# A change to a kernel

A Trainium2 kernel in Tile. Each change is traced through the code before it is run; then its result is given, and at the end why.

## The inputs

From the reference program:

~~~python
D_MODEL = 1024
BATCH = 1
SEQ = 2048
DEPTH = 1
CHUNK = 64
A_HEADS = 4
A_HEAD_DIM = 64
A_WIDTH = A_HEADS * A_HEAD_DIM
SGU_BLOCK = 128
B_WIDTH = 256
CONV_WIDTH = 31
C_HEADS = 8
C_HEAD_DIM = 64
C_WIDTH = C_HEADS * C_HEAD_DIM
DECAY_LORA = 64
ICLR_LORA = 64
MIX_WIDTH = A_WIDTH + B_WIDTH + C_WIDTH
PLE_DIM = 256
C_SHIFT_COLS = 3 * C_WIDTH + DECAY_LORA + ICLR_LORA
IN_COLS = 3 * A_WIDTH + 3 * B_WIDTH + C_SHIFT_COLS + C_WIDTH
RMS_EPS = 1e-6
LN_EPS = 1e-5
GN_EPS = 64e-5
DECAY_SCALE = math.exp(-0.5)
kernel_name = "hybrid_sgu_conformer_rwkv7_stream"
_drawn_inputs = setup_inputs
def setup_inputs(seed: int = 0) -> dict:
    key = jax.random.key(seed)
    ks = jax.random.split(key, 40)
    f32 = jnp.float32
    def nrm(k, shape, scale):
        return jax.random.normal(k, shape, f32) * scale
    def gain(k, shape):
        return 1.0 + 0.05 * jax.random.normal(k, shape, f32)
    L = DEPTH
    return {
        'x': nrm(ks[0], (BATCH, SEQ, D_MODEL), 1.0),
        'p': nrm(ks[1], (DEPTH, BATCH, SEQ, PLE_DIM), 1.0),
        'pre_norm_g': gain(ks[2], (L, D_MODEL)),
        'w_in': nrm(ks[3], (L, D_MODEL, IN_COLS), D_MODEL ** -0.5),
        'sgu_ln_g': gain(ks[4], (L, A_WIDTH)),
        'sgu_ln_b': nrm(ks[5], (L, A_WIDTH), 0.01),
        'sgu_w': nrm(ks[6], (L, A_HEADS, SGU_BLOCK, SGU_BLOCK), SGU_BLOCK ** -0.5),
        'sgu_b': 1.0 + nrm(ks[7], (L, A_HEADS, SGU_BLOCK), 0.1),
        'conv_w': nrm(ks[8], (L, CONV_WIDTH, B_WIDTH), CONV_WIDTH ** -0.5),
        'conv_b': nrm(ks[9], (L, B_WIDTH), 0.01),
        'conv_ln_g': gain(ks[10], (L, B_WIDTH)),
        'conv_ln_b': nrm(ks[11], (L, B_WIDTH), 0.01),
        'pw_w': nrm(ks[12], (L, B_WIDTH, B_WIDTH), B_WIDTH ** -0.5),
        'pw_b': nrm(ks[13], (L, B_WIDTH), 0.01),
        'shift_mu': jax.random.uniform(ks[14], (L, C_SHIFT_COLS), f32),
        'w0': nrm(ks[15], (L, C_WIDTH), 0.5),
        'w_up': nrm(ks[16], (L, DECAY_LORA, C_WIDTH), 0.5 * DECAY_LORA ** -0.5),
        'a0': nrm(ks[17], (L, C_WIDTH), 0.5),
        'a_up': nrm(ks[18], (L, ICLR_LORA, C_WIDTH), 0.5 * ICLR_LORA ** -0.5),
        'k_k': 0.85 + nrm(ks[19], (L, C_WIDTH), 0.05),
        'k_a': gain(ks[20], (L, C_WIDTH)),
        'r_k': nrm(ks[21], (L, C_HEADS, C_HEAD_DIM), 0.1),
        'lnx_g': gain(ks[22], (L, C_WIDTH)),
        'lnx_b': nrm(ks[23], (L, C_WIDTH), 0.01),
        'w_out': nrm(ks[24], (L, MIX_WIDTH, D_MODEL), MIX_WIDTH ** -0.5),
        'post_norm_g': gain(ks[25], (L, D_MODEL)),
        'ple_w': nrm(ks[26], (L, PLE_DIM, D_MODEL), PLE_DIM ** -0.5),
        'ple_gate_w': nrm(ks[27], (L, D_MODEL, D_MODEL), D_MODEL ** -0.5),
        'ple_gate_b': nrm(ks[28], (L, D_MODEL), 0.01),
    }
def setup_inputs(seed=0):
    import zlib
    import numpy as np
    out = dict(_drawn_inputs(seed))
    spreads = {}
    factors = {'sgu_ln_g': 4.287,
     'sgu_ln_b': 46.773,
     'conv_b': 8.0,
     'conv_ln_g': 4.609,
     'conv_ln_b': 59.558,
     'pw_b': 40.9,
     'k_k': 64.0,
     'lnx_b': 30.131,
     'ple_gate_b': 43.271,
     'sgu_b': 4.385,
     'w_up': 4.712,
     'k_a': 5.031,
     'lnx_g': 6.005}
    for name, (base, spread) in spreads.items():
        noise = np.random.default_rng([zlib.crc32(name.encode()), seed]).standard_normal(out[name].shape)
        drawn = base * np.exp(spread * noise) if base else spread * noise
        out[name] = __import__('jax').numpy.asarray(drawn.astype(out[name].dtype))
    for name, factor in factors.items():
        out[name] = (out[name] * factor).astype(out[name].dtype)
    return out
~~~

## The kernel

This version passes the check below. Parts that the changes do not touch are left out, as marked.

~~~python
import heapq
import math
from collections import defaultdict, deque
from contextlib import ExitStack
import concourse.bass as bass
import concourse.tile as tile
from concourse import mybir
from concourse.masks import make_identity
from concourse._compat import with_exitstack
F32 = mybir.dt.float32
F32R = mybir.dt.float32r
AF = mybir.ActivationFunctionType
ALU = mybir.AluOpType
AX = mybir.AxisListType
T = 2048
D = 1024
HT = 1024
DECAY = math.exp(-0.5)
RMS_EPS = 1e-6
LN_EPS = 1e-5
GN_EPS = 64e-5
# ... lines 22 to 28 stand in the diff
    nc = tc.nc
    sb = ctx.enter_context(tc.tile_pool(name="sb", bufs=1))
    psp = ctx.enter_context(tc.tile_pool(name="ps", bufs=1, space=bass.MemoryType.PSUM))
    dr = ctx.enter_context(tc.tile_pool(name="dr", bufs=1, space=bass.MemoryType.DRAM))
    ab_s = dr.tile([4, 128, T], F32, name="ab_s")
    ar_s = dr.tile([32, 128, 4, 128], F32, name="ar_s")
    bk_s = dr.tile([32, 128, 4, 2, 64], F32, name="bk_s")
    v_s = dr.tile([T, 2, 4, 64], F32, name="v_s")
    bo_s = dr.tile([4, 128, T], F32, name="bo_s")
    sg_s = dr.tile([4, 128, T], F32, name="sg_s")
    mx_s = dr.tile([T, D], F32, name="mx_s")
    uid = [0]
# ... lines 41 to 48 stand in the diff
        heap = []
        for i, g in enumerate(streams):
            heapq.heappush(heap, (next(g), i, g))
        while heap:
            t, i, g = heapq.heappop(heap)
            at(t)
            try:
                heapq.heappush(heap, (next(g), i, g))
            except StopIteration:
                pass
    def zps():
        return psp.tile([128, 1024], F32, tag="z", bufs=2, name=nm("z"))
    def mps(shape=(128, 512), tag="m"):
        return psp.tile(list(shape), F32, tag=tag, bufs=2, name=nm(tag))
    ident = sb.tile([128, 128], F32, name="ident")
    make_identity(nc, ident)
    ones64 = sb.tile([128, 128], F32, name="ones64")
# ... lines 66 to 68 left out
    onesm = sb.tile([128, 128], F32, name="onesm")
    nc.gpsimd.memset(onesm, 1.0 / 256.0)
    mask = sb.tile([128, 128], F32, name="mask")
    nc.gpsimd.memset(mask, 1.0)
    for lo in (0, 64):
        nc.gpsimd.affine_select(out=mask[lo:lo + 64, 0:64], in_=mask[lo:lo + 64, 0:64],
                                compare_op=ALU.is_gt, fill=0.0, base=0,
                                pattern=[[1, 64]], channel_multiplier=-1)
# ... lines 77 to 90 stand in the diff
        if dup == 0:
            nc.vector.tensor_copy(out=pick, in_=base)
        else:
            sel = sb.tile([128, 1], F32, name="sel")
            for q in range(4):
                nc.gpsimd.memset(sel[32 * q:32 * q + 32], 1.0)
# ... lines 97 to 107 stand in the diff
    vc = sb.tile([128, V_N], F32, name="vc")
    nc.scalar.copy(vc, vps)
    om = sb.tile([128, 17], F32, name="om")
    nc.vector.tensor_scalar(out=om[:, 0:13], in0=vc[:, V_MU:V_MU + 13], scalar1=-1.0, scalar2=1.0,
                            op0=ALU.mult, op1=ALU.add)
    nc.vector.tensor_scalar(out=om[:, 13:17], in0=vc[:, V_KA:V_KA + 4], scalar1=-1.0, scalar2=1.0,
                            op0=ALU.mult, op1=ALU.add)
    def col(i):
        return vc[:, i:i + 1]
    epsr = sb.tile([128, 3], F32, name="epsr")
# ... lines 118 to 136 stand in the diff
    cps = mps((128, 2, 128))
    for hd in range(4):
        ct, lo = hd // 2, 64 * (hd % 2)
        nc.tensor.matmul(cps[lo:lo + 64, ct, :], lhsT=lnb[:, hd * 64:hd * 64 + 64], rhs=swt[:, hd, :],
                         start=True, stop=False)
        nc.tensor.matmul(cps[lo:lo + 64, ct, :], lhsT=one1, rhs=sbr[:, hd * 128:hd * 128 + 128],
                         start=False, stop=True)
    nc.vector.tensor_copy(out=cmat, in_=cps)
    zl = sb.tile([128, 13], F32, name="zl")
    halo = sb.tile([128, 2, 30], F32, name="halo")
    nc.gpsimd.memset(halo, 0.0)
    pc = sb.tile([128, 32, 4], F32, name="pc")
    def rstd(dst, src, scale, eps_col, n):
# ... lines 150 to 162 stand in the diff
        rstd(rs, ssq, 1.0 / D, 0, 4)
        for i in range(4):
            nc.vector.tensor_scalar(out=xt[i], in0=xt[i], scalar1=rs[:, i:i + 1], scalar2=None, op0=ALU.mult)
        for k in range(8):
            tp = mps()
            for i in range(4):
                nc.tensor.transpose(tp[:, i * 128:(i + 1) * 128], xt[i][:, k * 128:(k + 1) * 128], ident)
            nc.scalar.activation(h[:, 0, k, :], tp, AF.Identity, scale=col(V_PRE + k))
            nc.vector.scalar_tensor_tensor(out=h[:, 1, k, :], in0=tp, scalar=col(V_PRE + k),
# ... lines 172 to 180 stand in the diff
    def gemm(ws, hs):
        z = zps()
        for g in range(2):
            o = z[:, g * 512:(g + 1) * 512]
            n = 0
            for k in range(8):
                for a, b in ((0, 0), (0, 1), (1, 0)):
                    nc.tensor.matmul(o, lhsT=ws[a][:, k * 128:(k + 1) * 128], rhs=hs[g][:, b, k, :],
# ... lines 189 to 196 stand in the diff
        if half == 1:
            nc.vector.scalar_tensor_tensor(out=o[:, 0:1], in0=zl[:, j:j + 1], scalar=col(V_MU + j),
                                           in1=o[:, 0:1], op0=ALU.mult, op1=ALU.add)
        else:
            nc.scalar.copy(zl[:, j:j + 1], z[:, HT - 1:HT])
        return o
    def ch(t):
        return t.rearrange("p (c s) -> p c s", s=64)
# ... lines 205 to 215 left out
        for half in range(2):
# ... lines 217 to 220 left out
        for half in range(2):
            yield half * NG - 0.9
            H[half] = [build_h(2 * half), build_h(2 * half + 1)]
            for n, ct in enumerate(ORDER):
                yield half * NG + n
                Z[half, ct] = gemm(W[half, ct], H[half])
    def s_lora(half, st):
        b0 = half * NG
# ... lines 229 to 236 stand in the diff
    def s_conv(half, ct, st):
# ... lines 238 to 253 stand in the diff
        for i in range(1, 31):
            yield b0 + TG[6 + ct] + 1 + i * 0.6
            nc.vector.scalar_tensor_tensor(out=ac, in0=y[:, i:i + HT], scalar=col(V_CW + 2 * i + ct), in1=ac,
                                           op0=ALU.mult, op1=ALU.add)
    def s_prep(half, p, st):
        b0 = half * NG
# ... lines 260 to 267 stand in the diff
            nc.tensor.matmul(lp, lhsT=wup_t[0:64, p * 128:(p + 1) * 128], rhs=wa[0:64, g * 512:(g + 1) * 512],
                             start=True, stop=True)
            nc.scalar.activation(sw[:, 8 * g:8 * g + 8, 1:65], lp.rearrange("p (c s) -> p c s", s=64),
                                 AF.Sigmoid, bias=col(V_W0 + p))
            lp = mps(tag="c")
# ... lines 273 to 282 stand in the diff
        yield b0 + TG[12 + p] + 0.1
        at(b0 + TG[12 + p] - 5)
        rs_ = shift(p, half, Z[half, 12 + p])
        yield b0 + TG[16 + p] + 0.1
# ... lines 287 to 293 stand in the diff
            nc.tensor.matmul(sp, lhsT=ones64, rhs=rn[:, g * 512:(g + 1) * 512], start=True, stop=True)
            nc.vector.tensor_scalar(out=rn[:, g * 512:(g + 1) * 512], in0=sp, scalar1=1e-12, scalar2=None,
                                    op0=ALU.max)
        nc.scalar.activation(rn, rn, AF.Sqrt)
        nc.vector.reciprocal(rn, rn)
        nc.vector.scalar_tensor_tensor(out=rn, in0=ks_, scalar=col(V_KK + p), in1=rn,
                                       op0=ALU.mult, op1=ALU.mult)
        yield b0 + TG[20 + p] + 0.1
        at(b0 + TG[20 + p] - 5)
# ... lines 303 to 309 stand in the diff
            nc.vector.tensor_tensor(out=ar[:, :, 64:128], in0=ch(rs_)[:, c8], in1=ep[:, c8, 1:65], op=ALU.mult)
            c0 = 16 * half + 8 * g
            nc.sync.dma_start(out=ar_s[c0:c0 + 8, :, p, :].rearrange("c p s -> p c s"), in_=ar)
        nc.gpsimd.tensor_tensor(out=rn, in0=rn, in1=ic, op=ALU.mult)
        nc.scalar.activation(ic, ic, AF.Identity, scale=col(V_KA + p), bias=om[:, 13 + p:14 + p])
# ... lines 315 to 321 stand in the diff
        nc.vector.tensor_tensor(out=rn, in0=rn, in1=em, op=ALU.mult)
        nc.vector.tensor_tensor(out=em, in0=ks_, in1=em, op=ALU.mult)
        for par in range(2):
            lo = 64 * par
# ... lines 326 to 332 stand in the diff
                nc.tensor.transpose(tp[:, i * 128:(i + 1) * 128],
                                    vs_[:, g * 512 + i * 128:g * 512 + (i + 1) * 128], ident)
            nc.scalar.copy(vt[:, g * 512:(g + 1) * 512], tp)
        for par in range(2):
            nc.sync.dma_start(
                out=v_s[t0:t0 + HT, par, p, :].rearrange("(i t) d -> t i d", t=128),
                in_=vt.rearrange("t (i e d) -> t i e d", e=2, d=64)[:, :, par, :])
        yield b0 + TG[20 + p] + 1.6
# ... lines 341 to 344 left out
            sl = slice(g * 512, (g + 1) * 512)
            nc.tensor.matmul(sp, lhsT=ones64, rhs=rs_[:, sl], start=True, stop=True)
            nc.vector.tensor_tensor(out=vs_[:, sl], in0=sp, in1=vs_[:, sl], op=ALU.mult)
        nc.sync.dma_start(out=bo_s[p, :, t0:t0 + HT], in_=vs_)
    def s_sgu(half, st):
        b0 = half * NG
        t0 = half * HT
        va = []
# ... lines 353 to 363 stand in the diff
            for i in range(2):
                for ct in range(2):
                    b = 2 * b2 + i
                    nc.tensor.transpose(tp[:, i, ct * 128:(ct + 1) * 128], va[ct][:, b * 128:(b + 1) * 128], ident)
            rs2 = sb.tile([128, 2], F32, tag="rs2", bufs=2, name=nm("rs2"))
            for i in range(2):
                bst = sb.tile([128, 6], F32, tag="st", bufs=4, name=nm("st"))
                nc.vector.bn_stats(out=bst, in_=tp[:, i, :])
                nc.vector.bn_aggr(out=mv[:, 2 * b2 + i, :], in_=bst)
            rstd(rs2, mv[:, 2 * b2:2 * b2 + 2, 1], 1.0, 1, 2)
            for i in range(2):
                b = 2 * b2 + i
                nc.vector.tensor_scalar(out=vn[b // 4][:, b % 4, :], in0=tp[:, i, :], scalar1=mv[:, b, 0:1],
                                        scalar2=rs2[:, i:i + 1], op0=ALU.subtract, op1=ALU.mult)
# ... lines 378 to 390 stand in the diff
                    for e in range(2):
                        hd = 2 * ct + e
                        nc.tensor.matmul(mp[64 * e:64 * e + 64, b, :],
                                         lhsT=vn[g][:, b, hd * 64:hd * 64 + 64], rhs=swt[:, hd, :],
                                         start=True, stop=True)
                og = oa.rearrange("p (g b t) -> p g b t", g=2, t=128)[:, g]
                nc.vector.scalar_tensor_tensor(out=og, in0=mp, scalar=col(V_SG + ct),
                                               in1=cmat[:, ct, :].unsqueeze(1).to_broadcast([128, 4, 128]),
                                               op0=ALU.mult, op1=ALU.add)
            nc.vector.tensor_tensor(out=oa, in0=oa, in1=ga, op=ALU.mult)
            nc.sync.dma_start(out=ab_s[ct, :, t0:t0 + HT], in_=oa)
    def s_pw(half, st):
        b0 = half * NG
# ... lines 404 to 416 stand in the diff
            vp = mps()
            for ct in range(2):
                nc.tensor.matmul(vp, lhsT=onesm, rhs=sq[:, ct * 512:(ct + 1) * 512], start=(ct == 0), stop=(ct == 1))
            nc.scalar.activation(rb[:, sl], vp, AF.Sqrt, bias=epsr[:, 1:2])
        nc.vector.reciprocal(rb, rb)
        for ct in range(2):
            nc.vector.tensor_tensor(out=cv[ct], in0=cv[ct], in1=rb, op=ALU.mult)
            nc.scalar.activation(cv[ct], cv[ct], AF.Silu, scale=col(V_CG + ct), bias=col(V_CBB + ct))
# ... lines 425 to 433 stand in the diff
                for k in range(2):
                    nc.tensor.matmul(pp, lhsT=pw_t[:, k, ct * 128:(ct + 1) * 128], rhs=cv[k][:, sl],
                                     start=(k == 0), stop=(k == 1))
                nc.vector.scalar_tensor_tensor(out=ob[:, sl], in0=pp, scalar=col(V_PB + ct), in1=gb[:, sl],
                                               op0=ALU.add, op1=ALU.mult)
            nc.sync.dma_start(out=ab_s[2 + ct, :, t0:t0 + HT], in_=ob)
    S = []
    S += [s_weights(), s_gemm()]
    for half in range(2):
        st = {}
        S += [s_lora(half, st), s_conv(half, 0, st), s_conv(half, 1, st)]
        S += [s_prep(half, p, st) for p in range(4)]
        S += [s_sgu(half, st), s_pw(half, st)]
    def split(dst_hi, dst_lo, src):
        nc.scalar.copy(dst_hi, src)
# ... lines 449 to 457 stand in the diff
    fq = deque()
    now = [0]
    forced = defaultdict(list)
    def fill(budget):
        f = now[0]
        used = 0.0
        at(P2 + 0.4 * f)
        for g in forced.pop(f, []):
# ... lines 466 to 470 left out
                used += next(fq[0][1])
            except StopIteration:
                fq.popleft()
        now[0] += 1
    def hot():
        at(P2 + 0.4 * now[0] - 8)
    def load_chunk(u, s, i):
# ... lines 478 to 508 stand in the diff
            lo = 64 * par
            for p in range(4):
                nc.tensor.matmul(sp[:, par, p, :], lhsT=bk[lo:lo + 64, p, :], rhs=ar[lo:lo + 64, p, :],
                                 start=True, stop=True)
        for par in range(2):
            nc.vector.tensor_tensor(out=mk[:, par], in0=sp[:, par],
                                    in1=mask.unsqueeze(1).to_broadcast([128, 4, 128]), op=ALU.mult)
        for q in range(4):
            par, s0 = q // 2, 32 * (q % 2)
            nc.scalar.copy(gd[32 * q:32 * q + 32, 4 * i:4 * i + 4, :], mk[32 * q:32 * q + 32, par, :, s0:s0 + 32])
        tp = mps((128, 4, 128))
        for p in range(4):
            nc.tensor.transpose(tp[:, p, :], bk[:, p, :], ident)
# ... lines 522 to 545 stand in the diff
        for q in (1, 3):
            nc.gpsimd.memset(tt[32 * q:32 * q + 32, :, 0:32], 0.0)
        return ()
    def below1(u):
        zp = mps((128, 16, 32))
        for cp in range(16):
            for par in range(2):
# ... lines 553 to 559 stand in the diff
        yield 1.1
    def below2(u):
        zs, td, tt = u["zs"], u["td"], u["tt"]
        tp = mps((128, 16, 32))
        for cp in range(16):
            for par in range(2):
                lo = 64 * par
                nc.tensor.matmul(tp[lo:lo + 32, cp, :], lhsT=zs[lo + 32:lo + 64, cp, :],
                                 rhs=td[lo + 32:lo + 64, cp, :], start=True, stop=True, tile_position=(lo + 32, lo))
        for par in range(2):
            lo = 64 * par
            nc.scalar.copy(tt[lo:lo + 32, :, 32:64], tp[lo:lo + 32])
        yield 1.1
    def chain(s, u, i, state, yc):
        c = 4 * s + i
        ar, uv, mk, bt, tt = u["ar"][i], u["uv"][i], u["mk"][i], u["bt"][i], u["tt"]
# ... lines 576 to 578 left out
        for p in range(4):
            for par in range(2):
                lo = 64 * par
                o = rp[lo:lo + 64, p * 64:(p + 1) * 64]
                nc.tensor.matmul(o, lhsT=mk[:, par, p, 0:64], rhs=uv[:, par, p * 64:(p + 1) * 64],
                                 start=True, stop=False)
                nc.tensor.matmul(o, lhsT=ar[lo:lo + 64, p, 0:64], rhs=state[lo:lo + 64, p * 64:(p + 1) * 64],
                                 start=False, stop=True)
        rc = sb.tile([128, 256], F32, tag="rc", bufs=2, name=nm("rc"))
# ... lines 588 to 590 left out
        for p in range(4):
            for par in range(2):
                lo = 64 * par
                nc.tensor.matmul(up[lo:lo + 64, p * 64:(p + 1) * 64], lhsT=tt[lo:lo + 64, 4 * i + p, :],
                                 rhs=rc[lo:lo + 64, p * 64:(p + 1) * 64], start=True, stop=True)
        nc.vector.tensor_copy(out=uv[0:64, 0, :], in_=up[0:64, :])
        nc.scalar.copy(uv[64:128, 1, :], up[64:128, :])
# ... lines 598 to 601 left out
        for p in range(4):
            for par in range(2):
                lo = 64 * par
                nc.tensor.matmul(sp[lo:lo + 64, p * 64:(p + 1) * 64], lhsT=bt[:, p, lo:lo + 64],
                                 rhs=uv[:, par, p * 64:(p + 1) * 64], start=True, stop=True)
        st2 = sb.tile([128, 256], F32, tag="st2", bufs=3, name=nm("st2"))
        nc.vector.tensor_tensor(out=st2, in0=sp, in1=state, op=ALU.add)
# ... lines 609 to 613 left out
        for p in range(4):
            for par in range(2):
                lo = 64 * par
                o = yp[lo:lo + 64, p, :]
                nc.tensor.matmul(o, lhsT=state[lo:lo + 64, p * 64:(p + 1) * 64], rhs=ar[lo:lo + 64, p, 64:128],
                                 start=True, stop=False)
                nc.tensor.matmul(o, lhsT=uv[:, par, p * 64:(p + 1) * 64], rhs=mk[:, par, p, 64:128],
                                 start=False, stop=True)
        nc.scalar.copy(yc[:, :, 64 * (i % 2):64 * (i % 2) + 64], yp)
# ... lines 623 to 632 stand in the diff
        for h in range(8):
            st = sb.tile([128, 6], F32, tag="st", bufs=4, name=nm("st"))
            nc.vector.bn_stats(out=st, in_=yv[:, h, :])
            nc.vector.bn_aggr(out=gmv[:, h, :], in_=st)
        grs = sb.tile([128, 8], F32, tag="grs", bufs=2, name=nm("grs"))
        rstd(grs, gmv[:, :, 1], 1.0, 2, 8)
        for h in range(8):
# ... lines 640 to 649 stand in the diff
        yn, bs, oc = F[t]
        yt = mps((128, 4, 128))
        for p in range(4):
            nc.tensor.transpose(yt[:, p, :], yn[:, p * 128:(p + 1) * 128], ident)
        yield 0.43
        for p in range(4):
            nc.scalar.activation(oc[:, 4 + p, :], yt[:, p, :], AF.Identity, scale=col(V_LG + p),
# ... lines 657 to 663 stand in the diff
        tsl = slice(t * 128, (t + 1) * 128)
        oT = F[t]
        mx = zps()
        for nh in range(2):
            n = 0
            for k in range(8):
                for a, b in ((0, 0), (0, 1), (1, 0)):
                    nc.tensor.matmul(mx[:, nh * 512:(nh + 1) * 512], lhsT=oT[a][:, k, :],
# ... lines 672 to 691 stand in the diff
        gw.append(hl)
        return ()
# ... lines 694 to 709 stand in the diff
        for b in range(2):
            tp = mps((128, 4, 128))
            for k in range(4):
                nc.tensor.transpose(tp[:, k, :], x2[:, (4 * b + k) * 128:(4 * b + k + 1) * 128], ident)
            nc.scalar.copy(xT[0][:, 4 * b:4 * b + 4, :], tp)
            nc.vector.tensor_tensor(out=xT[1][:, 4 * b:4 * b + 4, :], in0=tp,
                                    in1=xT[0][:, 4 * b:4 * b + 4, :], op=ALU.subtract)
    def gate_mm(i):
        tsl = slice(i * 128, (i + 1) * 128)
# ... lines 719 to 725 stand in the diff
            pp = mps(tag="c")
            pps.append(pp)
            n = 0
            for k in range(2):
                for a, b in ((0, 0), (0, 1), (1, 0)):
                    nc.tensor.matmul(pp, lhsT=pT[:, a, k, :], rhs=gw[8 + k][b][:, sl], start=(n == 0), stop=(n == 5))
                    n += 1
                    yield 0.216
            n = 0
            for k in range(8):
                for a, b in ((0, 0), (0, 1), (1, 0)):
                    nc.tensor.matmul(gz[:, sl], lhsT=xT[a][:, k, :], rhs=gw[k][b][:, sl],
# ... lines 738 to 740 left out
            nc.vector.tensor_tensor(out=ot[:, sl], in0=gz[:, sl], in1=gbb[:, sl], op=ALU.add)
            nc.scalar.activation(ot[:, sl], ot[:, sl], AF.Sigmoid)
            nc.vector.tensor_tensor(out=ot[:, sl], in0=pp, in1=ot[:, sl], op=ALU.mult)
            nc.vector.tensor_tensor(out=ot[:, sl], in0=ot[:, sl], in1=x2[:, sl], op=ALU.add)
        nc.sync.dma_start(out=out[tsl, :], in_=ot)
    NS = 8
    BUD = 2.7
    U = [{} for _ in range(NS + 1)]
    def call(fn, *a):
        def g():
            fn(*a)
# ... lines 752 to 758 stand in the diff
        nc.gpsimd.memset(state, 0.0)
        for i in range(4):
            load_chunk(U[0], 0, i)
            for _ in scores(U[0], i):
                pass
        inverse(U[0])
        for _ in below1(U[0]):
# ... lines 766 to 772 stand in the diff
        nc.sync.dma_start(out=pg, in_=post_g.partition_broadcast(128))
        for s in range(NS):
# ... lines 775 to 799 stand in the diff
                    forced[f].append(norm1(t, yc))
                    forced[f + 2].append(norm2(t))
                    fq.append((f + 4, outgemm(t)))
            U[s].clear()
        for _ in range(6):
            fill(BUD)
        while fq:
# ... lines 807 to 811 left out
        for i in range(16):
            at(P2 + 0.4 * P3 + 1.4 * i)
            for n, _ in enumerate(gate_mm(i)):
# ... lines 815 to 819 left out
_NAMES = ["x", "w_in", "vecs", "wup", "pw_w", "sgu_wt", "sgu_lnb", "sgu_b",
          "w_out", "post_g", "p_t", "ple_w", "gate_w", "gate_b"]
def _layout(i):
# ... lines 823 to 830 left out
    return {
# ... lines 832 to 844 left out
        "gate_b": c(i["ple_gate_b"][0]),
    }
def kernel(**inputs):
# ... lines 848 to 853 left out
    for name in _NAMES:
        a = laid[name]
        arrays[f"in_{name}_dram"] = a
        args.append(nc.dram_tensor(f"in_{name}_dram", a.shape, mybir.dt.from_np(a.dtype), kind="ExternalInput").ap())
    args.append(nc.dram_tensor("out_0_dram", (T, D), F32, kind="ExternalOutput").ap())
# ... lines 859 to 862 left out
~~~

## The check

Each version is built for the chip and then run in the instruction-level simulator with its race detector on. The run must end, and the outputs must be finite and agree with the reference within bounds. A version can fail by a data race, a semaphore race, a deadlock, NaN or inf, wrong values, a read of memory that it has not written, or a refusal by the build. The simulator fills memory that was never written with NaN and refuses most reads of bytes that still belong to an earlier tile. Tile gives a tile its slot at its first write; tiles of one tag take their slots in the order in which the code first writes them, while other ready work may be reordered; a deadlock over slots is found when the kernel is built.

## Change 1, to the kernel above

~~~diff
--- before.py
+++ after.py
@@ -22,7 +22,7 @@
 V_PRE, V_MU, V_W0, V_A0, V_KK, V_KA, V_RK, V_LG, V_LB = 0, 8, 21, 25, 29, 33, 37, 41, 45
 V_CB, V_CG, V_CBB, V_PB, V_SG, V_CW = 49, 51, 53, 55, 57, 59
 V_N = 59 + 62
-NT4 = 32
+BUFS = {"L": 11, "mk": 7, "inv": 5, "w": 6, "jk": 1, "pg": 1, "yc": 2, "yn": 1, "h": 2}
 @with_exitstack
 def hybrid_kernel(ctx, tc, x, w_in, vecs, wup, pw_w, sgu_wt, sgu_lnb, sgu_b,
                   w_out, post_g, p_t, ple_w, gate_w, gate_b, out):
@@ -41,8 +41,8 @@
     def nm(s):
         uid[0] += 1
         return f"{s}{uid[0]}"
-    def t4(shape=(128, 1024), dt=F32):
-        return sb.tile(list(shape), dt, tag="t4", bufs=NT4, name=nm("t4_"))
+    def new(tag, shape=(128, 1024), dt=F32):
+        return sb.tile(list(shape), dt, tag=tag, bufs=BUFS[tag], name=nm(tag))
     def at(v):
         tc.cur_priority = int(v * 1000)
     def run(streams):
@@ -77,14 +77,14 @@
         nc.gpsimd.affine_select(out=mask[lo:lo + 64, 64:128], in_=mask[lo:lo + 64, 64:128],
                                 compare_op=ALU.is_ge, fill=0.0, base=0,
                                 pattern=[[1, 64]], channel_multiplier=-1)
-    rst = t4((128, 16, 65))
+    rst = new("inv", (128, 16, 65))
     nc.gpsimd.memset(rst, 1.0)
     nc.gpsimd.memset(rst[:, :, 0:1], 0.0)
     tinit = sb.tile([128, 16, 32], F32, name="tinit")
-    pick = t4((128, 16, 32))
+    pick = new("mk", (128, 16, 32))
     nc.gpsimd.memset(tinit, 0.0)
     for dup in range(2):
-        base = sb.tile([128, 16, 32], F32, name=f"base{dup}", tag="t4", bufs=NT4)
+        base = new("mk", (128, 16, 32))
         nc.gpsimd.memset(base, 1.0)
         nc.gpsimd.affine_select(out=base, in_=base, compare_op=ALU.is_equal, fill=0.0,
                                 base=-dup, pattern=[[-2, 16], [1, 32]], channel_multiplier=0)
@@ -97,11 +97,11 @@
                 nc.gpsimd.affine_select(out=sel[32 * q:32 * q + 32], in_=sel[32 * q:32 * q + 32],
                                         compare_op=ALU.is_ge, fill=0.0, base=-16,
                                         pattern=[[0, 1]], channel_multiplier=1)
-            df = sb.tile([128, 16, 32], F32, name="df", tag="t4", bufs=NT4)
+            df = new("mk", (128, 16, 32))
             nc.vector.tensor_tensor(out=df, in0=base, in1=pick, op=ALU.subtract)
             nc.vector.scalar_tensor_tensor(out=tinit, in0=df, scalar=sel, in1=pick,
                                            op0=ALU.mult, op1=ALU.add)
-    vrow = t4((V_N, 128))
+    vrow = new("mk", (V_N, 128))
     nc.sync.dma_start(out=vrow, in_=vecs)
     vps = mps((128, V_N))
     nc.tensor.transpose(vps, vrow, ident[:V_N, :V_N])
@@ -118,19 +118,18 @@
     nc.gpsimd.memset(epsr[:, 0:1], RMS_EPS)
     nc.gpsimd.memset(epsr[:, 1:2], LN_EPS)
     nc.gpsimd.memset(epsr[:, 2:3], GN_EPS)
-    wpt = t4()
+    wpt = new("jk")
     wup_t = wpt[:, 0:512]
     nc.scalar.dma_start(out=wup_t, in_=wup)
     pw_t = wpt[:, 512:1024].rearrange("p (k n) -> p k n", k=2)
     nc.scalar.dma_start(out=pw_t, in_=pw_w.rearrange("(k p) n -> p k n", p=128))
-    swc = t4()
-    swt = swc[:, 0:512].rearrange("p (h i) -> p h i", h=4)
+    swt = new("yc", (128, 4, 128))
     nc.scalar.dma_start(out=swt, in_=sgu_wt)
     nc.gpsimd.memset(swt[64:128, :, 0:64], 0.0)
-    cmat = swc[:, 512:768].rearrange("p (k i) -> p k i", k=2)
-    lnb = sb.tile([128, 256], F32, name="lnb", tag="t4", bufs=NT4)
+    cmat = new("yn", (128, 2, 128))
+    lnb = new("mk", (128, 256))
     nc.scalar.dma_start(out=lnb, in_=sgu_lnb.partition_broadcast(128))
-    sbr = t4((1, 512))
+    sbr = new("mk", (1, 512))
     nc.scalar.dma_start(out=sbr, in_=sgu_b)
     one1 = sb.tile([1, 64], F32, name="one1")
     nc.gpsimd.memset(one1, 1.0)
@@ -150,13 +149,13 @@
         nc.scalar.activation(dst, src, AF.Sqrt, scale=scale, bias=epsr[:, eps_col:eps_col + 1])
         nc.vector.reciprocal(dst, dst)
     def build_h(g):
-        h = sb.tile([128, 2, 8, 512], F32R, tag="h", bufs=2, name=nm("h"))
+        h = new("h", (128, 2, 8, 512), F32R)
         ssq = sb.tile([128, 4], F32, tag="ssq", bufs=2, name=nm("ssq"))
         xt = []
         for i in range(4):
-            xi = t4()
+            xi = new("mk")
             nc.sync.dma_start(out=xi, in_=x[(4 * g + i) * 128:(4 * g + i + 1) * 128, :])
-            junk = t4()
+            junk = new("mk")
             nc.scalar.activation(junk, xi, AF.Square, accum_out=ssq[:, i:i + 1])
             xt.append(xi)
         rs = sb.tile([128, 4], F32, tag="rs", bufs=2, name=nm("rs"))
@@ -172,9 +171,9 @@
                                            in1=h[:, 0, k, :], op0=ALU.mult, op1=ALU.subtract)
         return h
     def load_w(ct):
-        wr = t4()
+        wr = new("w")
         nc.sync.dma_start(out=wr, in_=w_in[ct])
-        ws = [t4((128, 1024), F32R) for _ in range(2)]
+        ws = [new("w", dt=F32R) for _ in range(2)]
         nc.scalar.copy(ws[0], wr)
         nc.gpsimd.tensor_tensor(out=ws[1], in0=wr, in1=ws[0], op=ALU.subtract)
         return ws
@@ -189,8 +188,8 @@
                                      start=(n == 0), stop=(n == 23))
                     n += 1
         return z
-    def shift(j, half, z):
-        o = t4()
+    def shift(j, half, z, tag="L"):
+        o = new(tag)
         nc.scalar.activation(o, z, AF.Identity, scale=om[:, j:j + 1])
         nc.vector.scalar_tensor_tensor(out=o[:, 1:], in0=z[:, :HT - 1], scalar=col(V_MU + j), in1=o[:, 1:],
                                        op0=ALU.mult, op1=ALU.add)
@@ -229,8 +228,8 @@
         yield b0 + TG[24] + 0.1
         zz = Z[half, 24]
         at(b0 + TG[24] - 5)
-        o = shift(12, half, zz)
-        wa = t4()
+        o = shift(12, half, zz, "mk")
+        wa = new("pg")
         nc.scalar.activation(wa[0:64, :], o[0:64, :], AF.Tanh)
         nc.vector.tensor_copy(out=wa[64:128, :], in_=o[64:128, :])
         st["wa"] = wa
@@ -238,16 +237,16 @@
         b0 = half * NG
         yield b0 + TG[8 + ct] + 0.1
         at(b0 + TG[8 + ct] - 5)
-        sg = t4()
+        sg = new("mk")
         nc.scalar.activation(sg, Z[half, 8 + ct], AF.Sigmoid)
         yield b0 + TG[6 + ct] + 0.1
         at(b0 + TG[6 + ct] - 5)
-        y = t4((128, 1054))
+        y = new("inv", (128, 1054))
         nc.vector.tensor_copy(out=y[:, 0:30], in_=halo[:, ct, :])
         nc.vector.tensor_tensor(out=y[:, 30:], in0=Z[half, 6 + ct], in1=sg, op=ALU.mult)
         if half == 0:
             nc.vector.tensor_copy(out=halo[:, ct, :], in_=y[:, 1024:1054])
-        ac = t4()
+        ac = new("inv")
         st["cv", ct] = ac
         nc.vector.tensor_scalar(out=ac, in0=y[:, 0:HT], scalar1=col(V_CW + ct), scalar2=col(V_CB + ct),
                                 op0=ALU.mult, op1=ALU.add)
@@ -260,8 +259,8 @@
         t0 = half * HT
         yield b0 + TG[12 + p] - 1
         wa = st["wa"]
-        sw = t4((128, 16, 65))
-        ic = t4()
+        sw = new("L", (128, 16, 65))
+        ic = new("L")
         nc.gpsimd.memset(sw[:, :, 0:1], 0.0)
         for g in range(2):
             lp = mps(tag="c")
@@ -273,10 +272,10 @@
             nc.tensor.matmul(lp, lhsT=wup_t[64:128, p * 128:(p + 1) * 128],
                              rhs=wa[64:128, g * 512:(g + 1) * 512], start=True, stop=True)
             nc.scalar.activation(ic[:, g * 512:(g + 1) * 512], lp, AF.Sigmoid, bias=col(V_A0 + p))
-        ep = t4((128, 16, 65))
+        ep = new("L", (128, 16, 65))
         nc.vector.tensor_tensor_scan(ep.rearrange("p c s -> p (c s)"), rst.rearrange("p c s -> p (c s)"),
                                      sw.rearrange("p c s -> p (c s)"), 0.0, ALU.mult, ALU.add)
-        em = t4()
+        em = new("L")
         nc.scalar.activation(ch(em), ep[:, :, 1:65], AF.Exp, scale=DECAY)
         nc.scalar.activation(ep, ep, AF.Exp, scale=-DECAY)
         nc.scalar.copy(pc[:, 16 * half:16 * half + 16, p], ep[:, :, 64])
@@ -287,7 +286,7 @@
         at(b0 + TG[16 + p] - 5)
         ks_ = shift(4 + p, half, Z[half, 16 + p])
         yield b0 + TG[16 + p] + 0.5
-        rn = t4()
+        rn = new("L")
         nc.scalar.activation(rn, ks_, AF.Square, scale=col(V_KK + p))
         for g in range(2):
             sp = mps()
@@ -303,7 +302,7 @@
         vs_ = shift(8 + p, half, Z[half, 20 + p])
         yield b0 + TG[20 + p] + 0.5
         for g in range(2):
-            ar = t4((128, 8, 128))
+            ar = new("L", (128, 8, 128))
             c8 = slice(8 * g, 8 * g + 8)
             nc.vector.scalar_tensor_tensor(out=ar[:, :, 0:64], in0=ch(rn)[:, c8], scalar=-1.0,
                                            in1=ep[:, c8, 0:64], op0=ALU.mult, op1=ALU.mult)
@@ -315,7 +314,7 @@
         nc.gpsimd.tensor_tensor(out=ks_, in0=ks_, in1=ic, op=ALU.mult)
         yield b0 + TG[20 + p] + 1.1
         at(b0 + TG[20 + p] - 4)
-        sg = t4()
+        sg = new("mk")
         nc.scalar.activation(sg, Z[half, 25 + p], AF.Silu)
         nc.sync.dma_start(out=sg_s[p, :, t0:t0 + HT], in_=sg)
         yield b0 + TG[20 + p] + 1.2
@@ -326,7 +325,7 @@
             dst = bk_s[16 * half:16 * half + 16, lo:lo + 64, p, :, :].rearrange("c p k s -> p k c s")
             nc.sync.dma_start(out=dst[:, par], in_=ch(rn)[lo:lo + 64])
             nc.sync.dma_start(out=dst[:, 1 - par], in_=ch(em)[lo:lo + 64])
-        vt = t4()
+        vt = new("L")
         for g in range(2):
             tp = mps()
             for i in range(4):
@@ -353,11 +352,11 @@
         for ct in range(2):
             yield b0 + TG[2 + ct] + 0.1
             at(b0 + TG[2 + ct] - 5)
-            o = t4()
+            o = new("mk")
             nc.scalar.copy(o, Z[half, 2 + ct])
             va.append(o)
         yield b0 + TG[3] + 0.5
-        vn = [t4((128, 4, 256)) for _ in range(2)]
+        vn = [new("mk", (128, 4, 256)) for _ in range(2)]
         mv = sb.tile([128, 8, 2], F32, tag="mv", bufs=2, name=nm("mv"))
         for b2 in range(4):
             tp = mps((128, 2, 256))
@@ -378,13 +377,13 @@
         for ct in range(2):
             yield b0 + TG[4 + ct] + 0.1
             at(b0 + TG[4 + ct] - 5)
-            ga = t4()
+            ga = new("mk")
             nc.scalar.activation(ga, Z[half, 4 + ct], AF.Silu)
             yield b0 + TG[ct] + 0.1
             at(b0 + TG[ct] - 5)
             nc.vector.tensor_tensor(out=ga, in0=Z[half, ct], in1=ga, op=ALU.mult)
             yield b0 + TG[ct] + 0.5
-            oa = t4()
+            oa = new("mk")
             for g in range(2):
                 mp = mps((128, 4, 128))
                 for b in range(4):
@@ -404,13 +403,13 @@
         t0 = half * HT
         yield b0 + NG - 3
         cv = [st["cv", ct] for ct in range(2)]
-        rb = t4()
+        rb = new("mk")
         for g in range(2):
             sl = slice(g * 512, (g + 1) * 512)
             mp = mps()
             for ct in range(2):
                 nc.tensor.matmul(mp, lhsT=onesm, rhs=cv[ct][:, sl], start=(ct == 0), stop=(ct == 1))
-            sq = t4()
+            sq = new("mk")
             for ct in range(2):
                 nc.vector.tensor_tensor(out=cv[ct][:, sl], in0=cv[ct][:, sl], in1=mp, op=ALU.subtract)
                 nc.scalar.activation(sq[:, ct * 512:(ct + 1) * 512], cv[ct][:, sl], AF.Square)
@@ -425,9 +424,9 @@
         for ct in range(2):
             yield b0 + TG[10 + ct] + 0.1
             at(b0 + TG[10 + ct] - 5)
-            gb = t4()
+            gb = new("mk")
             nc.scalar.activation(gb, Z[half, 10 + ct], AF.Silu)
-            ob = t4()
+            ob = new("mk")
             for g in range(2):
                 sl = slice(g * 512, (g + 1) * 512)
                 pp = mps()
@@ -449,9 +448,9 @@
         nc.vector.tensor_tensor(out=dst_lo, in0=src, in1=dst_hi, op=ALU.subtract)
     run(S)
     P2 = 2 * NG
-    wo = [sb.tile([128, 8, 1024], F32R, tag="h", bufs=2, name=f"wo{i}") for i in range(2)]
+    wo = [new("h", (128, 8, 1024), F32R) for _ in range(2)]
     def load_wo(k):
-        wr = t4()
+        wr = new("w")
         nc.sync.dma_start(out=wr, in_=w_out[k * 128:(k + 1) * 128, :])
         nc.scalar.copy(wo[0][:, k, :], wr)
         nc.gpsimd.tensor_tensor(out=wo[1][:, k, :], in0=wr, in1=wo[0][:, k, :], op=ALU.subtract)
@@ -478,31 +477,32 @@
         if i == 0:
             u.update({"ar": [], "bt": [], "bk": [], "uv": [], "mk": []})
         c = 4 * s + i
-        arbt = t4((128, 2, 4, 128))
+        arbt = new("L", (128, 2, 4, 128))
+        nc.sync.dma_start(out=arbt[:, 0], in_=ar_s[c])
         if i % 2 == 0:
-            u["bk2"] = t4((128, 2, 4, 128))
-            u["uv2"] = uv2 = t4((128, 2, 2, 256))
-            for par in range(2):
-                lo = 64 * par
-                nc.gpsimd.memset(uv2[lo:lo + 64, :, par, :], 0.0)
-                lo = 64 - lo
-                for j in range(2):
-                    nc.sync.dma_start(out=uv2[lo:lo + 64, j, par, :],
-                                      in_=v_s[(c + j) * 64:(c + j + 1) * 64, par].rearrange("t q d -> t (q d)"))
+            u["bk2"] = new("L", (128, 2, 4, 128))
         bk = u["bk2"][:, i % 2]
-        nc.sync.dma_start(out=arbt[:, 0], in_=ar_s[c])
         nc.sync.dma_start(out=bk, in_=bk_s[c].rearrange("p q k s -> p q (k s)"))
         u["ar"].append(arbt[:, 0])
         u["bt"].append(arbt[:, 1])
         u["bk"].append(bk)
-        u["uv"].append(u["uv2"][:, i % 2])
-        return ()
+    def load_v(u, s, j):
+        c = 4 * s + 2 * j
+        uv2 = new("L", (128, 2, 2, 256))
+        for par in range(2):
+            lo = 64 * par
+            nc.gpsimd.memset(uv2[lo:lo + 64, :, par, :], 0.0)
+            lo = 64 - lo
+            for k in range(2):
+                nc.sync.dma_start(out=uv2[lo:lo + 64, k, par, :],
+                                  in_=v_s[(c + k) * 64:(c + k + 1) * 64, par].rearrange("t q d -> t (q d)"))
+        u["uv"] += [uv2[:, 0], uv2[:, 1]]
     def scores(u, i):
         if i == 0:
-            u["sA"] = t4((128, 2, 16, 32))
-        gd = u["sA"][:, 0]
+            u["e1"] = new("inv", (128, 2, 16, 32))
+        gd = u["e1"][:, 0]
         ar, bk, bt = u["ar"][i], u["bk"][i], u["bt"][i]
-        mk = t4((128, 2, 4, 128))
+        mk = new("mk", (128, 2, 4, 128))
         u["mk"].append(mk)
         sp = zps().rearrange("p (e q s) -> p e q s", e=2, q=4)
         for par in range(2):
@@ -522,24 +522,24 @@
         nc.scalar.copy(bt, tp)
         yield 2.15
     def inverse(u):
-        gd, tl = u["sA"][:, 0], u["sA"][:, 1]
-        ml = t4((128, 32, 32))
+        gd, tmp2 = u["e1"][:, 0], u["e1"][:, 1]
+        ml = new("inv", (128, 32, 32))
         nc.vector.transpose(out=ml.rearrange("l t s -> l (t s)"),
                             in_=gd.rearrange("p c t -> p t c").unsqueeze(2).to_broadcast([128, 32, 2, 16]))
+        tl = gd
         nc.vector.tensor_copy(out=tl, in_=tinit)
-        tmp2 = t4((128, 2, 16, 32))
         for m in range(31, 0, -1):
             j0 = m // 2
             nj = 16 - j0
-            tmp = tmp2[:, m % 2]
+            tmp = tmp2
             nc.vector.tensor_tensor(out=tmp[:, :nj, :m], in0=tl[:, j0:, m:m + 1].to_broadcast([128, nj, m]),
                                     in1=ml[:, m, :m].unsqueeze(1).to_broadcast([128, nj, m]), op=ALU.mult)
             nc.vector.tensor_tensor(out=tl[:, j0:, :m], in0=tl[:, j0:, :m], in1=tmp[:, :nj, :m], op=ALU.add)
-        tdn = t4((128, 2, 16, 32))
+        tdn = new("inv", (128, 2, 16, 32))
         u["td"], u["tn"] = td, tn = tdn[:, 0], tdn[:, 1]
         nc.vector.transpose(out=td.rearrange("p c (j d) -> p j d c", d=2), in_=tl.rearrange("l j s -> l (j s)"))
         nc.vector.transpose(out=tn.rearrange("p c t -> p (c t)"), in_=td.rearrange("p c t -> p (c t)"))
-        u["tt"] = tt = t4((128, 16, 64))
+        u["tt"] = tt = new("inv", (128, 16, 64))
         for q in range(4):
             s0 = 32 * (q % 2)
             nc.scalar.copy(tt[32 * q:32 * q + 32, :, s0:s0 + 32], td[32 * q:32 * q + 32])
@@ -553,7 +553,7 @@
                 lo = 64 * par
                 nc.tensor.matmul(zp[lo + 32:lo + 64, cp, :], lhsT=u["mk"][cp // 4][lo:lo + 32, par, cp % 4, 32:64],
                                  rhs=u["tn"][lo:lo + 32, cp, :], start=True, stop=True, tile_position=(lo, lo + 32))
-        u["zs"] = zs = t4((128, 16, 32))
+        u["zs"] = zs = u["e1"][:, 1]
         for par in range(2):
             lo = 64 * par + 32
             nc.scalar.copy(zs[lo:lo + 32], zp[lo:lo + 32])
@@ -623,10 +623,10 @@
         return st2
     F = {}
     def norm1(t, yc):
-        yn = yc[:, 1].rearrange("p q t -> p (q t)")
+        yn = new("yn", (128, 512))
         yk = mps()
         for p in range(4):
-            nc.tensor.transpose(yk[:, p * 128:(p + 1) * 128], yc[:, 0, p, :], ident)
+            nc.tensor.transpose(yk[:, p * 128:(p + 1) * 128], yc[:, p, :], ident)
         yield 0.43
         yv = yk.rearrange("t (h d) -> t h d", d=64)
         gmv = sb.tile([128, 8, 2], F32, tag="gmv", bufs=2, name=nm("gmv"))
@@ -640,10 +640,10 @@
             nc.vector.tensor_scalar(out=yn[:, h * 64:(h + 1) * 64], in0=yv[:, h, :], scalar1=gmv[:, h, 0:1],
                                     scalar2=grs[:, h:h + 1], op0=ALU.subtract, op1=ALU.mult)
         tsl = slice(t * 128, (t + 1) * 128)
-        bs = t4((128, 2, 4, 128))
+        bs = new("w", (128, 2, 4, 128))
         nc.sync.dma_start(out=bs[:, 0], in_=bo_s[:, :, tsl].rearrange("q p t -> p q t"))
         nc.sync.dma_start(out=bs[:, 1], in_=sg_s[:, :, tsl].rearrange("q p t -> p q t"))
-        oc = t4((128, 8, 128))
+        oc = new("w", (128, 8, 128))
         nc.sync.dma_start(out=oc[:, 0:4, :], in_=ab_s[:, :, tsl].rearrange("q p t -> p q t"))
         F[t] = (yn, bs, oc)
     def norm2(t):
@@ -657,7 +657,7 @@
                                  bias=col(V_LB + p))
         nc.vector.tensor_tensor(out=oc[:, 4:8, :], in0=oc[:, 4:8, :], in1=bs[:, 0], op=ALU.add)
         nc.vector.tensor_tensor(out=oc[:, 4:8, :], in0=oc[:, 4:8, :], in1=bs[:, 1], op=ALU.mult)
-        oT = [t4((128, 8, 128), F32R) for _ in range(2)]
+        oT = [new("w", (128, 8, 128), F32R) for _ in range(2)]
         split(oT[0], oT[1], oc)
         F[t] = oT
     def outgemm(t):
@@ -672,20 +672,23 @@
                                      rhs=wo[b][:, k, nh * 512:(nh + 1) * 512], start=(n == 0), stop=(n == 23))
                     n += 1
                     yield 0.216
-        jk = t4()
+        jk = new("jk")
         sq = sb.tile([128, 1], F32, tag="sq1", bufs=2, name=nm("sq"))
         nc.scalar.activation(jk, mx, AF.Square, accum_out=sq)
         rstd(sq, sq, 1.0 / D, 0, 1)
         nc.vector.scalar_tensor_tensor(out=jk, in0=mx, scalar=sq, in1=pg, op0=ALU.mult, op1=ALU.mult)
         nc.sync.dma_start(out=mx_s[tsl, :], in_=jk)
-    gw, gbt = [], []
+    gw, gbt, PL = [], [], []
     def load_gate(k):
-        wr = t4()
         if k == 10:
-            nc.sync.dma_start(out=wr, in_=gate_b.partition_broadcast(128))
-            gbt.append(wr)
+            gbb = new("jk")
+            nc.sync.dma_start(out=gbb, in_=gate_b.partition_broadcast(128))
+            gbt.append(gbb)
             return ()
-        hl = [t4((128, 1024), F32R) for _ in range(2)]
+        wr = new("w")
+        if k == 8:
+            PL.append(new("h", (128, 2, 2, 1024), F32R))
+        hl = [PL[0][:, k - 8, j] if k >= 8 else new("L" if k < 5 else "mk", dt=F32R) for j in range(2)]
         src = gate_w[k * 128:(k + 1) * 128, :] if k < 8 else ple_w[(k - 8) * 128:(k - 7) * 128, :]
         nc.sync.dma_start(out=wr, in_=src)
         split(hl[0], hl[1], wr)
@@ -694,16 +697,16 @@
     G = {}
     def gate_in(i):
         tsl = slice(i * 128, (i + 1) * 128)
-        x2 = t4()
+        x2 = new("inv")
         nc.sync.dma_start(out=x2, in_=mx_s[tsl, :])
-        xi = t4()
+        xi = new("inv")
         nc.sync.dma_start(out=xi, in_=x[tsl, :])
         nc.vector.tensor_tensor(out=x2, in0=x2, in1=xi, op=ALU.add)
-        pt = t4((128, 2, 128))
+        pt = new("yn", (128, 2, 128))
         nc.sync.dma_start(out=pt, in_=p_t.rearrange("(k p) t -> p k t", p=128)[:, :, tsl])
-        pT = t4((128, 2, 2, 128), F32R)
+        pT = new("yc", (128, 2, 2, 128), F32R)
         split(pT[:, 0], pT[:, 1], pt)
-        xT = [t4((128, 8, 128), F32R) for _ in range(2)]
+        xT = [new("w", (128, 8, 128), F32R) for _ in range(2)]
         G[i] = (x2, pT, xT)
     def gate_tr(i):
         x2, pT, xT = G[i]
@@ -719,7 +722,7 @@
         x2, pT, xT = G.pop(i)
         gbb = gbt[0]
         gz = zps()
-        ot = t4()
+        ot = new("inv")
         pps = []
         for nh in range(2):
             sl = slice(nh * 512, (nh + 1) * 512)
@@ -752,7 +755,7 @@
             return
             yield
         return g()
-    pg = t4()
+    pg = new("pg")
     with tc.manual_schedule(engines={mybir.EngineType.PE}):
         at(P2)
         state = sb.tile([128, 256], F32, tag="st2", bufs=3, name="state0")
@@ -766,7 +769,9 @@
             pass
         for _ in below2(U[0]):
             pass
-        for i in range(4):
+        for j in range(2):
+            load_v(U[0], 0, j)
+        for i in range(2):
             load_chunk(U[1], 1, i)
         for k in range(8):
             load_wo(k)
@@ -775,25 +780,27 @@
             f = now[0]
             if s + 1 < NS:
                 un = U[s + 1]
+                forced[f + 0].append(call(load_chunk, un, s + 1, 2))
                 forced[f + 0].append(scores(un, 0))
-                forced[f + 0].append(scores(un, 1))
-                forced[f + 1].append(scores(un, 2))
-                forced[f + 1].append(scores(un, 3))
-                forced[f + 1].append(call(inverse, un))
-                forced[f + 9].append(below1(un))
+                forced[f + 1].append(scores(un, 1))
+                forced[f + 2].append(scores(un, 2))
+                forced[f + 3].append(call(load_chunk, un, s + 1, 3))
+                forced[f + 4].append(scores(un, 3))
+                forced[f + 4].append(call(inverse, un))
+                forced[f + 6].append(call(load_v, un, s + 1, 0))
+                forced[f + 10].append(below1(un))
                 forced[f + 11].append(below2(un))
+                forced[f + 12].append(call(load_v, un, s + 1, 1))
             if s + 2 < NS:
                 forced[f + 9].append(call(load_chunk, U[s + 2], s + 2, 0))
                 forced[f + 9].append(call(load_chunk, U[s + 2], s + 2, 1))
-                forced[f + 10].append(call(load_chunk, U[s + 2], s + 2, 2))
-                forced[f + 11].append(call(load_chunk, U[s + 2], s + 2, 3))
             if s == NS - 1:
                 for k in range(11):
                     forced[f + 4 + k].append(call(load_gate, k))
             for i in range(4):
                 if i % 2 == 0:
-                    yc = t4((128, 2, 4, 128))
-                state = chain(s, U[s], i, state, yc[:, 0])
+                    yc = new("yc", (128, 4, 128))
+                state = chain(s, U[s], i, state, yc)
                 if i % 2 == 1:
                     t = 2 * s + i // 2
                     f = now[0]
~~~

### Trace

1. Hunks in order.
 - `NT4`/`t4` are replaced by `BUFS` and `new(tag, ...)`: L 11, mk 7, inv 5, w 6, jk 1, pg 1, yc 2, yn 1, h 2.
 - Setup: `rst` to inv; `pick`, `base`, `df`, `vrow`, `lnb`, `sbr` to mk; `wpt` to jk; `swt` to yc; `cmat` to yn.
 - First phase: `xi`, `junk` and gates to mk; weights to w; `s_prep` tiles to L; conv `y`, `ac` to inv; `wa` to pg.
 - `load_chunk` loses its uv part, which becomes `load_v`; `scores` uses `u["e1"]` (inv) and mk.
 - `inverse`: `tl = gd`, one `tmp2`; `zs` is `u["e1"][:, 1]`.
 - `norm1`: `yn` gets its own tag, `yc` loses its second half; `bs`, `oc`, `oT` go to w.
 - `outgemm`: `jk = new("jk")`. `load_gate`: `gbb` in jk, `wr` in w, `PL` in h, the rest in L or mk.
 - `gate_in`/`gate_mm`: inv, yn, yc, w. `pg` goes to pg. The forced schedule is re-timed.

2. Space. Old, before padding: 32 slots of 1054*4 = 4216 bytes = 134912. New without h, also before padding: L 11*4160 = 45760; mk 7*4096 = 28672; inv 5*4216 = 21080; w 6*4096 = 24576; jk 4096; pg 4096; yc 2*2048 = 4096; yn 2048. The sum is 134424, below the old figure, and h is unchanged. No space fault.

3. `inverse` aliasing. Does `tl = gd` lose data? `ml` is transposed from `gd` before `tensor_copy(out=tl, in_=tinit)`, and the tile's access history orders the write after the read. `tmp2` is the other half of e1; one buffer only serialises the loop. `zs` overwrites `tmp2` after the loop, and rows 32:64 and 96:128 are written before `below2` reads them. Closed.

4. uv. Who fills `u["uv"]`? `load_chunk` with i == 0 creates the list; `load_v` j = 0 appends entries 0 and 1, j = 1 appends 2 and 3. Both `load_v` calls for unit 0 precede its chain. For later units they run at f+6 and f+12. `below2(un)` at f+11 fills the part of `tt` that the next chain reads, so a unit must have at least 12 fills; the lines with the fills are left out, and 12 fits three per chain. At 12, f+12 is the next unit's first fill, before chain i = 2 reads `u["uv"][2]`. The memset and the DMAs cover both halves of uv2. Closed.

5. L, steady state. Unit s holds 4 arbt + 2 uv2 = 6; the next unit has arbt0, arbt1 and one bk2: 9. At f+0 arbt2 and the second bk2 make 11. At f+3 arbt3 is the twelfth, served by the first bk2 (last read in `scores(un, 1)` at f+1) or by arbt0 of chain 0. Later loads follow chains that are earlier in PE order. Closed.

6. mk, steady state. Four of unit s plus `scores(un, 0..2)` make 7. The eighth, at f+4, takes mk(s,0), released after chain 0, which PE has already been given. Closed. inv: `tt(s)`, e1, ml, tdn, `tt(s+1)` are 5; the next e1 follows `below2`. Closed. First-phase L and mk depend on ORDER, which is left out; no fault is shown there.

7. w in the last unit (s = 7). Does `wr` of k = 8 block oT15? `PL` is in tag h, whose two slots hold `wo` until the last `outgemm`, so wr8 and wr9 stay. With bs15, oc15, wr8, wr9 the count is 4; oT15 needs 2 more, freed by `outgemm(14)`, which is earlier in `fq`. Six fit exactly. `PL` then waits for `outgemm(15)`, which does not need `PL`. Closed. Gate tiles: k = 0..4 use 10 L and k = 5..7 use 6 mk, released by the last chains. Closed.

8. jk. One slot. Users: `wpt`, one `jk` for each `outgemm(t)`, and `gbb = new("jk")` at k == 10. When is `gbb` first written? `forced[f + 4 + k]` with k = 10 gives f+14, f being the fill count at the start of unit 7. Six fills after the loop cover f+12 to f+17, so it runs among them.

9. When is `jk` of t = 15 first written? `outgemm(15)` is appended after chain 3 of unit 7, with f' = f+12 or later: `fq.append((f + 4, outgemm(t)))` makes it eligible at f+16 or later. It yields 0.216 for each of 48 matmuls, about 10.4, against `BUD = 2.7` a fill, so `jk = new("jk")` comes about three fills after that, f+19 or later, in the `while fq:` loop. Would another fill count change this? Any count from 12 up moves it only later, while `gbb` stays at f+14. So `gbb` precedes jk15 in the tag's order.

10. When is `gbb` released? `gate_mm(i)` takes `gbb = gbt[0]` and reads `gbb[:, sl]` for each i in 0..15, so its slot is free only after `gate_mm(15)`. That reads x2, which `gate_in(15)` loads from `mx_s[tsl, :]`. Those bytes come from `nc.sync.dma_start(out=mx_s[tsl, :], in_=jk)` in `outgemm(15)`. So jk15 waits for the slot of `gbb`, `gbb` waits for `gate_mm(15)`, and that waits for jk15. Could a second slot break the cycle? `"jk": 1`. Could jk15 be placed first? Tiles of one tag are first written in code order. The old code had `wr = t4()` for gate_b in a 32-slot pool, so this cycle is new.

11. Other tags. pg: `wa` of each half, then `pg`, in sequence. yn: `norm2(t)` reads `yn` at f+2, before `norm1(t+1)` six fills later. yc: two slots, each read by `norm1` in the fill after its pair. Operands are legal: gpsimd touches only SBUF, and `bs`, `oc` are DMA targets in SBUF. Nothing else is found.

12. Weighing: the space, aliasing and load timing close. The cycle between `gbb` and the last `outgemm`'s `jk` holds on every schedule, since it rests on the order of first writes and on true data dependences through `mx_s`. The build, which allots the slots, should find it before any value is computed. Forecast: a deadlock over tag jk.

Verdict before the run: it deadlocks (chance of passing: 4 in 100).

### Result

The version deadlocked.

~~~text
DeadlockException: Deadlock detected!
Tile jk1311_10828 (needed by I-10830, InstActivation from kernel.py::677) is waiting for a slot of tag 'jk' of pool 'sb' (bufs=1); all of that tag's slots are held by jk1306_10762.
If the tiles on a line above must be live at the same time, raise bufs= for their tag or give some of them another tag.
  line 866, in kernel: with tile.TileContext(nc, **_TC) as tc:
~~~

## Trying a fix

Steps 8 to 10 found this: `jk1306_10762` is `gbb`, and `jk1311_10828`, needed by I-10830, is the `jk` of `outgemm(15)`. The repair must give `gbb` a slot whose release needs nothing from `gate_mm`; tag pg has one at no cost in space.

~~~diff
--- before.py
+++ after.py
@@ -682,5 +682,5 @@
     def load_gate(k):
         if k == 10:
-            gbb = new("jk")
+            gbb = new("pg")
             nc.sync.dma_start(out=gbb, in_=gate_b.partition_broadcast(128))
             gbt.append(gbb)
~~~

`gbb` now follows `pg`, whose last reader is in `outgemm(15)` and needs neither `gbb` nor any gate result, so the cycle is gone. Both tiles are 4096 bytes and the space total stays. The risk is that `gbb` is traced before that last read and must wait for it, while other loads pass, as `PL` does behind `wo`. A hidden fault in the gate phase over inv, w or yc remains possible, but is less likely. Chance of passing: 85 in 100.

The patched version passed the check.

The run confirms that `gbb` in tag pg leaves no deadlock and that values and reads pass; the patched version was not run on a chip. The patch cures the fault for the check. The try puts its requirement wrongly: in either tag the slot that `gbb` takes is released only after `gate_mm(15)`. What counts is that no tile that must wait for that slot feeds `gate_mm`, and no tile of tag pg comes after `gbb`. It gives up an overlap: the gate bias can load only after the last read of `pg` in `outgemm(15)`. Another place is `"jk": 2`, at 4096 bytes more, 138520 in step 2's sum; whether that fits is not shown.

## Why change 1 failed

The rule, its first half from the check above: tiles of one tag take slots in the order of their first writes, and a slot is freed only after its last access. With one slot, a tile whose last reader depends on a later tile of the same tag can never be followed by it, even when that dependence runs through DRAM. Before the change the shared pool had other slots to give, so holding the bias to the end blocked nothing.

On a chip. The build stops while the instructions are being ordered, so no program exists and nothing reaches a chip.

The trace in hindsight. Step 10 decided it and holds, and step 9 supplied the order: 48 yields of 0.216 make 10.37, against 2.7 a fill. Step 2's sum recounts to 134424 against 134912, and step 7's six `w` tiles and six `mk` gate tiles recount too.

Steps 4, 8 and 9 rest on twelve fills for each unit, whose lines are left out. The gap from jk1306 to jk1311 supports the order of step 9. The patched version settles that slots, space and load timing elsewhere hold in this check; the trace named no second fault.

To carry over. When a shared slot pool is split into small tags, list for each tag every tile with its first write and last access. Then ask whether all the slots of the tag can be held at once by tiles whose last accesses each depend, even through DRAM, on a later tile of that tag that waits for a slot. With one slot, a single such tile is enough.
